# A change to a kernel

A Trainium2 kernel in raw Bass. Each change is traced through the code before it is run; then its result is given, and at the end why.

## The inputs

From the reference program:

~~~python
D_MODEL = 1024
BATCH = 1
SEQ = 512
DEPTH = 1
GDN_HEADS = 8
GDN_HEAD_DIM = 128
GDN_WIDTH = GDN_HEADS * GDN_HEAD_DIM
GDN_CHUNK = 64
CONV_K = 5
DIL_GROUPS = ((128, 1), (512, 4), (2048, 16))
DIL_N_GROUPS = 3
DIL_HEADS_PER_GROUP = 4
DIL_HEADS = DIL_N_GROUPS * DIL_HEADS_PER_GROUP
DIL_HEAD_DIM = 128
DIL_WIDTH = DIL_HEADS * DIL_HEAD_DIM
DIL_OUT_WIDTH = DIL_HEADS_PER_GROUP * DIL_HEAD_DIM
DIL_BLOCK = 64
REL_BUCKETS = 32
REL_MAX_DIST = 1024
D_FF = 4 * D_MODEL
EPS = 1e-6
NEG = -1e30
C_QA = 0
C_KA = C_QA + GDN_WIDTH
C_VA = C_KA + GDN_WIDTH
C_ZA = C_VA + GDN_WIDTH
C_AF = C_ZA + GDN_WIDTH
C_AB = C_AF + GDN_HEADS
C_BF = C_AB + GDN_HEADS
C_BB = C_BF + GDN_HEADS
C_QB = C_BB + GDN_HEADS
C_KB = C_QB + DIL_WIDTH
C_VB = C_KB + DIL_WIDTH
C_GA = C_VB + DIL_WIDTH
C_GB = C_GA + D_MODEL
IN_COLS = C_GB + D_MODEL
GRID_W = 64
HEAD_DIM = 64
RWKV_HEADS = 8
RWKV_WIDTH = RWKV_HEADS * HEAD_DIM
DECAY_RANK = 64
ICLR_RANK = 64
GATE_RANK = 128
NA_HEADS = 8
N_GROUPS = 4
def setup_inputs(seed=0):
    out = dict(first_inputs(seed))
    for name, value in second_inputs(seed + 1).items():
        if name != "x":
            out[name + "_2"] = value
    return out
def setup_inputs(seed=0):
    import zlib
    import numpy as np
    out = dict(_drawn_inputs(seed))
    spreads = {}
    factors = {'norm1_g_2': 5.305,
     'w_up_f_2': 3.574,
     'w_up_b_2': 3.596,
     'k_a_2': 2.777,
     'lnx_g_2': 64.0,
     'lnx_b_2': 64.0,
     'q_gain_2': 25.886,
     'k_gain_2': 27.119,
     'rpb_2': 31.662,
     'b_gate_2': 25.955,
     'norm2_g_2': 11.932,
     'b_router_group_2': 64.0,
     'b_router_expert_2': 28.2,
     'k_k_2': 7.341}
    for name, (base, spread) in spreads.items():
        noise = np.random.default_rng([zlib.crc32(name.encode()), seed]).standard_normal(out[name].shape)
        drawn = base * np.exp(spread * noise) if base else spread * noise
        out[name] = __import__('jax').numpy.asarray(drawn.astype(out[name].dtype))
    for name, factor in factors.items():
        out[name] = (out[name] * factor).astype(out[name].dtype)
    return out
~~~

## The kernel

This version passes the check below. Parts that the changes do not touch are left out, as marked.

~~~python
import math
from contextlib import ExitStack, contextmanager
from collections import namedtuple
import numpy as np
import concourse.bass as bass
from concourse import mybir
F32 = mybir.dt.float32
F32R = mybir.dt.float32r
ALU = mybir.AluOpType
ACT = mybir.ActivationFunctionType
AX = mybir.AxisListType.X
U32 = mybir.dt.uint32
ds = bass.ds
P = 128
T = 512
NT = T // P
D = 1024
KT = D // P
EPS = 1e-6
NEG = -1e30
CLIP = 0.0
GH, GD = 8, 128
# ... lines 23 to 30 left out
LINES, LINE = 9, 2 * P - 1
# ... lines 32 to 35 left out
NAROW, NAR = 64, 8
NEXP, NGRP, DE = 32, 4, 256
# ... lines 38 to 105 left out
    def link(self, ins):
        self.n += 1
        ins.then_inc(self.sem, 1)
        self.eng.wait_ge(self.sem, self.n)
# ... lines 110 to 113 left out
class Phase:
# ... lines 115 to 127 left out
    def sb(self, name, shape, dt=F32):
        return self.ctx.enter_context(self.nc.sbuf_tensor(f"{self.name}_{name}", shape, dt))
    def banks(self, n=8):
        return [self.ctx.enter_context(self.nc.psum_tensor(f"{self.name}_bank{i}", [P, 512], F32)) for i in range(n)]
# ... lines 132 to 140 left out
def norm_phase(nc, G, name, gain, first=None, gains=None, parts=None, early=()):
    with Phase(nc, name, "gain_in const_in set_ bsq broot x_ready xsq xroot h_ready turned parted early_in chain") as ph:
# ... lines 143 to 149 left out
        bank = ph.banks()
# ... lines 151 to 168 left out
        def _(act):
# ... lines 170 to 184 left out
            def take(t):
                for half in range(2):
                    act.wait_ge(s.turned, 2 * t + half + 1)
                    dst = (G.hT[:] if parts is None else parts[0][:])[:, 4 * half:4 * half + 4, t * P:(t + 1) * P]
# ... lines 189 to 268 left out
def attention_phase(nc, G, w_in, rel_bias, hot, band, lines_dram, early):
    W9, CH = 9, 10
    with Phase(nc, "att", "small line_mm lines_ready lines_out toep h_h h_l hi lo proj copied logits logits_taken "
# ... lines 272 to 286 left out
        bank = ph.banks()
        block = ph.block()
        LW = LINE + 1
# ... lines 290 to 318 left out
        def _(pool):
            for r in range(DHG * W9):
# ... lines 321 to 330 left out
                if 5 <= r < 5 + DHG:
# ... lines 332 to 334 left out
                    src = bass.AP(tensor=lines_dram.tensor, offset=lines_dram.offset + h * LINES * LW,
# ... lines 336 to 338 left out
        def _(pe):
            def chunk(i, c):
# ... lines 341 to 343 left out
                dst = bank[g % 2]
# ... lines 345 to 413 left out
        def _(act):
# ... lines 415 to 426 left out
            def copy(i, c):
# ... lines 428 to 431 left out
                src = bank[g % 2]
# ... lines 433 to 534 left out
def products(pe, bank, left, right, pairs, start=True, stop=True):
    for n, (l, r) in enumerate(pairs):
        pe.matmul(bank, left(0, l), right(0, r), start=(start and n == 0), stop=False)
        pe.matmul(bank, left(0, l), right(1, r), start=False, stop=False)
        ins = pe.matmul(bank, left(1, l), right(0, r), start=False, stop=(stop and n == len(pairs) - 1))
# ... lines 540 to 545 left out
def gdn_phase(nc, G, w_in, dt_row, alog_row, convw, norm_col, hh, hl, gc_dram, nt_dram, inv_dram, early, gate_cols):
    with Phase(nc, "gdn", "small h_h h_l ab abs_ sc1 sc2 sc3 gd cum cums expd gt turned gts gc_out gcb hi lo proj conv sq vs zs "
# ... lines 548 to 581 left out
        bank = ph.banks()
        block = ph.block()
        xr, yr, hr = (a.rearrange("p a b -> p (a b)") for a in (G.X[:], G.Y[:], G.hT[:]))
        TW = xr.rearrange("p (b m n c) -> p b m n c", b=2, m=4, n=NT)
# ... lines 586 to 614 left out
        def _(sp):
# ... lines 616 to 624 left out
            def decay_rows(h):
# ... lines 626 to 628 left out
                src = bass.AP(tensor=gc_dram.tensor, offset=gc_dram.offset + h * 16 * P, ap=[[0, P], [1, 16 * P]])
# ... lines 630 to 636 left out
            for p in periods:
# ... lines 638 to 641 left out
                if h is not None:
# ... lines 643 to 645 left out
                    for b in range(NBLK):
                        c0 = slice(b * HB, (b + 1) * HB)
                        src = NTm[c0, h % 2].rearrange("p d n c -> p (d n) c")
# ... lines 649 to 654 left out
                if h is not None:
# ... lines 656 to 665 left out
                    for b in range(NBLK):
                        c0 = slice(b * HB, (b + 1) * HB)
                        dst = TW[c0, h % 2].rearrange("p m n c -> p (m n) c")
                        sp.dma_start(dst[:, :, c0], inv_rows[(b % 2) * 4 + b // 2]).then_inc(s.inv_in, 16)
# ... lines 670 to 678 left out
            sp.wait_ge(s.o, GH - 1)
            for dst, view in early:
                sp.dma_start(dst, view).then_inc(s.gate_in, 16)
            sp.wait_ge(s.gate_in, 16 * len(early))
        @block.gpsimd
        def _(pool):
            c = Chain(pool, s.pchain)
            def lower(r):
                if r < nblocks:
                    pool.wait_ge(s.hi, r + 1)
                    pool.tensor_tensor(ws[:, r % 2, 1], raw[r], ws[:, r % 2, 0], ALU.subtract).then_inc(s.lo, 1)
            def solve(h, between=None):
                pool.wait_ge(s.nt_out, 128 * (h + 1))
                pool.tensor_tensor(NTm[:, h % 2, 0], NTm[:, h % 2, 0], NTm[:, h % 2, 1], ALU.add).then_inc(s.nadd, 1)
                X = XX[:, 0]
# ... lines 694 to 755 left out
        def _(pe):
# ... lines 757 to 761 left out
            def fill(g, n):
                for _ in range(n):
                    if g is None or not todo:
                        return
                    b, k = todo.pop(0)
                    if k == 0:
                        pe.wait_ge(s.lo, 4 * g + b + 1)
                        if b == 0 and g:
                            pe.wait_ge(s.conv, 3 * g)
                        elif b == 1 and g:
                            pe.wait_ge(s.zs, g)
                        elif g == GH:
                            pe.wait_ge(s.gs, b - 1)
                        elif b >= 2:
                            pe.wait_ge(s.conv, 3 * g + b - 1)
                    if g == 0 and b == 0:
                        pe.wait_ge(s.h_l, k + 1)
                    ins = products(pe, bank[b % 2][:, :], lambda part, k: ws[:, b % 2, part, k, :], lambda part, k: (hh, hl)[part][:, k, :],
                                   [(k, k)], start=(k == 0), stop=(k == KT - 1))
                    if k == KT - 1:
                        ins.then_inc(s.proj, 1)
# ... lines 783 to 802 left out
            def squares(h):
# ... lines 804 to 809 left out
                pe.matmul(bank[4][:, :], G.c("ones"), sq[:, 0, :], start=True, stop=True).then_inc(s.ssq, 1)
                pe.wait_ge(s.sq, 2 * h + 2)
                pe.matmul(bank[5][:, :], G.c("ones"), sq[:, 1, :], start=True, stop=True).then_inc(s.ssq, 1)
            def norm(j):
                pe.wait_ge(s.osq, j + 1)
                if j + 2 < GH:
                    pe.wait_ge(s.rnl, 2 * (j + 2) + 1)
                else:
                    pe.wait_ge(s.r, 6 * (j + 1))
                pe.matmul(bank[4][:, :], G.c("ones"), osqb[:, :], start=True, stop=True).then_inc(s.oss, 1)
# ... lines 820 to 846 left out
            def chain(i, h, g):
                b = i % 2
                for st in range(NT):
                    if st:
# ... lines 851 to 855 left out
                        fill(g, 2 - st % 2)
# ... lines 857 to 870 left out
                    fill(g, 1 + st % 2)
# ... lines 872 to 889 left out
                    fill(g, 2 - st % 2)
# ... lines 891 to 895 left out
            for p in periods:
                i, h, g = stages(p)
                if p == GH - 1:
                    g = GH
                todo = list(project(g)) if g is not None else []
                if p == -2:
                    fill(g, 16)
# ... lines 903 to 905 left out
                    pe.matmul(bank[3][:, 64:128], G.c("ones"), gd, start=True, stop=True).then_inc(s.cum, 1)
                    fill(g, 8)
                    pe.wait_ge(s.gt, 1)
                    pe.transpose(bank[4][:, 0:P], gt[:].rearrange("p h m d n -> p (h m d n)"), G.c("ident")).then_inc(s.turned, 1)
                    fill(g, 8)
# ... lines 911 to 916 stand in the diff
                    yz_mm(i, 0)
                    fill(g, 1)
                else:
# ... lines 920 to 926 stand in the diff
                    x_mm(i, 1)
                    fill(g, 3)
                if i is not None:
                    yz_mm(i, 1)
                if h is not None:
                    gram_kq(h)
                fill(g, 4)
# ... lines 934 to 937 left out
                fill(g, 3)
# ... lines 939 to 942 left out
                fill(g, 2)
                if i is not None:
                    chain(i, h, g)
                fill(g, 32)
        @block.scalar
        def _(act):
            c = Chain(act, s.achain)
            def higher(r):
                if r < nblocks:
                    act.wait_ge(w_ready[r % 2], 16 * (r // 2) + 16)
                    if r >= 2:
                        act.wait_ge(s.proj, r - 1)
                    act.activation(ws[:, r % 2, 0], raw[r], ACT.Copy).then_inc(s.hi, 1)
            def silu(g, b):
# ... lines 957 to 959 left out
                else:
                    c.link(act.activation(cv[:, b, :], cv[:, b, :], ACT.Silu))
                    act.activation(sq[:, b, :], cv[:, b, :], ACT.Square).then_inc(s.sq, 1)
# ... lines 963 to 965 left out
            def gate(u):
                act.wait_ge(s.proj, 4 * GH + u + 1)
# ... lines 968 to 973 left out
            for k in range(KT):
                act.activation(hh[:, k, :], G.hT[:, k, :], ACT.Copy).then_inc(s.h_h, 1)
                if k == 3:
                    higher(0)
            for p in periods:
                i, h, g = stages(p)
                if g is not None:
                    higher(4 * g + 1)
                elif p == GH - 2:
                    higher(4 * GH + 1)
# ... lines 984 to 992 left out
                if 0 <= p - 1 < GH:
                    act.wait_ge(s.o, p)
                    act.activation(osqb[:], bank[6][:, :], ACT.Square).then_inc(s.osq, 1)
# ... lines 996 to 1007 left out
                if 0 <= p - 1 < GH:
# ... lines 1009 to 1014 left out
                if g is not None:
                    higher(4 * g + 2)
# ... lines 1017 to 1021 left out
                    act.wait_ge(s.vtr, h + 1)
                    act.activation(vtok[:, h % 2], four(bank[7]), ACT.Copy).then_inc(s.vtok, 1)
                if g is not None:
                    silu(g, 0)
                    higher(4 * g + 3)
                if p == GH - 1:
# ... lines 1028 to 1035 stand in the diff
                    take_u(i, 1)
                if p == -2:
                    act.wait_ge(s.cums, 2)
                    act.activation(smv[K_NEG], smv[K_GC], ACT.Exp).then_inc(s.expd, 1)
                    act.activation(smv[K_EGL], smv[K_EGL], ACT.Exp)
                    act.activation(smv[K_ESUM], smv[K_ESUM], ACT.Exp).then_inc(s.expd, 1)
                if g is not None:
                    higher(4 * g + 4)
# ... lines 1044 to 1049 left out
                if p == GH - 1:
# ... lines 1051 to 1057 left out
        def _(dve):
# ... lines 1059 to 1078 left out
            def decays(h):
                dve.wait_ge(s.gcb, 16 * (h + 1))
                for d in range(2):
                    for n in range(NT):
                        ins = dve.scalar_tensor_tensor(Dx[:, d, n, :], gcB[:, 0, d, n * P:(n + 1) * P], sm[:, h, K_GC, d, n:n + 1], neg[:, d, :],
                                                       ALU.subtract, ALU.add)
# ... lines 1085 to 1088 left out
            def take_yz(i, l):
# ... lines 1090 to 1093 left out
                if l < 2:
                    c.link(dve.tensor_tensor(N, N, four(bank[3]), ALU.subtract))
                    dve.tensor_tensor(A, N, over4(G.c("ma", l * P, (l + 1) * P)), ALU.mult).then_inc(s.an, 1)
                dve.tensor_tensor(C, C, four(bank[2]), ALU.subtract).then_inc(s.ct, 1)
# ... lines 1098 to 1148 left out
            for k in range(KT):
                dve.wait_ge(s.h_h, k + 1)
                dve.tensor_tensor(hl[:, k, :], G.hT[:, k, :], hh[:, k, :], ALU.subtract).then_inc(s.h_l, 1)
# ... lines 1152 to 1171 left out
            for p in periods:
                i, h, g = stages(p)
                todo = [(g, b, tap) for b in range(3) for tap in (2, 0, 1, 3, 4)] if g is not None else []
                if p == -2:
# ... lines 1176 to 1181 left out
                    dve.tensor_tensor(smv[K_EGL], tot, smv[K_GC], ALU.subtract).then_inc(s.cums, 1)
# ... lines 1183 to 1218 left out
def merge_phase(nc, G, name, w_a, w_b, wg_dram, cols, w_out, gate_bias, parts, gate_room, ready, rooms):
    ka, kb = w_a.shape[0] // P, w_b.shape[0] // P
    with Phase(nc, name, "o_h o_l gate_h gate_l a_h a_l b_h b_l gate_mm a_mm b_mm sig part mixed bias_in next_in") as ph:
# ... lines 1222 to 1229 left out
        bank = ph.banks()
# ... lines 1231 to 1282 left out
        def _(pool):
            def low_gate(q, n):
                u = unit(q, n)
                pool.wait_ge(s.gate_h, u + 1)
                pool.tensor_tensor(wgs[:, u % 3, 1], wg[n], wgs[:, u % 3, 0], ALU.subtract).then_inc(s.gate_l, 1)
            def low_branches(q):
                pool.wait_ge(s.a_h, q + 1)
                pool.tensor_tensor(was[:, 1], wa[q % 2], was[:, 0], ALU.subtract).then_inc(s.a_l, 1)
                pool.wait_ge(s.b_h, q + 1)
                pool.tensor_tensor(wbs[:, 1], wb[:, q % 2], wbs[:, 0], ALU.subtract).then_inc(s.b_l, 1)
# ... lines 1293 to 1404 left out
def out_phase(nc, G, name, w_out, rows, gain, ms, out_room, branch_gain=None, parts=None, first_up=None, rows_dram=None, router=None):
    with Phase(nc, name, "w_h w_l m_h m_l done bsq mean broot gain_in x_ready xsq xroot h_ready turned parted up_in up_h up_l "
# ... lines 1407 to 1412 left out
        bank = ph.banks()
# ... lines 1414 to 1421 left out
        if router is not None:
            w_route, bias_row, lg = router
# ... lines 1424 to 1494 left out
        def _(act):
# ... lines 1496 to 1505 left out
            def squares(t):
                act.wait_ge(s.x_ready, t + 1)
                act.activation(h[:, t, :], G.X[:, t, :], ACT.Square, accum_out=ss[:, 3, t:t + 1]).then_inc(s.xsq, 1)
                act.wait_ge(s.xsq, t + 1)
                act.activation(ss[:, 4, t:t + 1], ss[:, 3, t:t + 1], ACT.Sqrt, bias=G.eps[:, 0:1], scale=1.0 / D).then_inc(s.xroot, 1)
            def take(t):
                for half in range(2):
                    act.wait_ge(s.turned, 2 * t + half + 1)
                    dst = (G.hT[:] if parts is None else parts[0][:])[:, 4 * half:4 * half + 4, t * P:(t + 1) * P]
                    act.activation(dst, four(bank[2 * t + half]), ACT.Copy).then_inc(s.parted, 1)
# ... lines 1516 to 1548 left out
        def _(pool):
            for k in range(KT):
                pool.wait_ge(s.w_h, k + 1)
                pool.tensor_tensor(ws[:, k, 1], wr[:, out_room[k % 4], :], ws[:, k, 0], ALU.subtract).then_inc(s.w_l, 1)
# ... lines 1553 to 1556 left out
        def _(dve):
# ... lines 1558 to 1595 left out
            for k in range(KT):
                dve.wait_ge(s.m_h, k + 1)
                dve.tensor_tensor(ms[:, k, 1], G.mT[:, k, :], ms[:, k, 0], ALU.subtract).then_inc(s.m_l, 1)
# ... lines 1599 to 1628 left out
def ffn_phase(nc, G, groups, view_up, view_down, hh, hl, wu, wus0, gains, gain_rows):
    with Phase(nc, "ff", "up_in down_in up_h up_l down_h down_l up relu square he_h he_l down added gain_in") as ph:
# ... lines 1631 to 1635 left out
        bank = ph.banks()
        block = ph.block()
        last = groups // 2 - 1
        he, rl = G.hT[:, 0:2, :], G.hT[:, 2:4, :]
        wus = ((wus0[:, :, 0, 0:DE], wus0[:, :, 1, 0:DE]), (wus1[:, 0], wus1[:, 1]))
        @block.sync
        def _(sp):
# ... lines 1643 to 1649 left out
            with sp.Fori(0, last) as i:
# ... lines 1651 to 1662 left out
        def _(pool):
            def low_up(i, j):
                pool.wait_ge(s.up_h, i * 2 + (j + 1))
                pool.tensor_tensor(wus[j][1], wu[:], wus[j][0], ALU.subtract).then_inc(s.up_l, 1)
            def low_down(i, j):
                pool.wait_ge(s.down_h, i * 2 + (j + 1))
                pool.tensor_tensor(wds[:, j, 1], wd[:], wds[:, j, 0], ALU.subtract).then_inc(s.down_l, 1)
# ... lines 1670 to 1672 left out
            with pool.Fori(0, last) as i:
# ... lines 1674 to 1677 left out
            low_down(last, 1)
        @block.tensor
        def _(pe):
            def up(i, j):
                pe.wait_ge(s.up_l, i * 2 + (j + 1))
                for f in range(2):
                    pe.wait_ge(s.relu, (i * 2 + j) * 2 + (f + 1))
# ... lines 1685 to 1687 left out
            def down(i, j):
                pe.wait_ge(s.down_l, i * 2 + (j + 1))
                pe.wait_ge(s.he_l, i * 2 + (j + 1))
# ... lines 1691 to 1697 left out
            with pe.Fori(0, last) as i:
# ... lines 1699 to 1702 left out
            up(last, 1)
            down(last, 0)
            down(last, 1)
        @block.scalar
        def _(act):
            act.sem_inc(s.relu, 4)
            def high_up(i, j):
                act.wait_ge(s.up_in, i * 32 + (j * 16 + 16))
                if not (isinstance(i, int) and i == 0):
# ... lines 1712 to 1714 left out
            def high_down(i, j):
                act.wait_ge(s.down_in, i * 32 + (j * 16 + 16))
                if not (isinstance(i, int) and i == 0):
                    act.wait_ge(s.down, i * 16 + 8 * (j - 1))
                act.activation(wds[:, j, 0], wd[:], ACT.Copy).then_inc(s.down_h, 1)
            def units(i, j):
                for f in range(2):
                    act.wait_ge(s.up, (i * 2 + j) * 2 + (f + 1))
# ... lines 1723 to 1728 stand in the diff
                act.activation(hes[:, j, 0], he, ACT.Copy).then_inc(s.he_h, 1)
            act.sem_inc(s.up_h, 1)
            high_up(0, 1)
            high_down(0, 0)
            units(0, 0)
# ... lines 1734 to 1738 left out
            with act.Fori(1, last) as i:
# ... lines 1740 to 1744 left out
                high_down(i + 1, 0)
            units(last, 0)
            high_down(last, 1)
            units(last, 1)
        @block.vector
# ... lines 1750 to 1760 stand in the diff
                for o in range(8):
                    y = G.Y[:, o // 2, (o % 2) * 512:(o % 2 + 1) * 512]
                    dve.wait_ge(s.down, (i * 2 + j) * 8 + (o + 1))
                    if isinstance(i, int) and i == 0 and j == 0:
                        dve.tensor_copy(y, bank[4 + o % 4][:, :]).then_inc(s.added, 1)
# ... lines 1766 to 1774 left out
            with dve.Fori(1, last) as i:
# ... lines 1776 to 1779 left out
            hidden(last, 1)
            add(last, 0)
            add(last, 1)
HALF = 64
OVER = 16
# ... lines 1785 to 1791 stand in the diff
        def tile(offset, *shape):
            flat = room[:, offset:offset + math.prod(shape)]
# ... lines 1794 to 1802 stand in the diff
        steps = ph.sb("steps", [P, 2, MORE])
        seven2 = ph.sb("seven2", [P, 2 * NT, MORE])
        es = ph.sb("es", [P, OVER])
        twice = ph.sb("twice", [P, PAIRS])
        bank = ph.banks(3)
        block = ph.block()
        @block.sync
        def _(sp):
            for q in range(3):
                load_experts(sp, weights, q, q)
# ... lines 1813 to 1827 stand in the diff
        @block.scalar
        def _(act):
            act.wait_ge(s.dif, 1)
            act.activation(w4[:, 1], w4[:, 1], ACT.Exp).then_inc(s.e1, 1)
            act.wait_ge(s.dif, 2)
            act.activation(c1[:, 6], c1[:, 6], ACT.Exp).then_inc(s.e2, 1)
        @block.vector
        def _(dve):
# ... lines 1836 to 1928 stand in the diff
        n = 2 * (q % 3) + e
        eng.dma_start(w.wgu[:, q % 3, e, 0], w.gate[2 * pair + e]).then_inc(w.g_ready[n], 16)
        eng.dma_start(w.wgu[:, q % 3, e, 1], w.up[2 * pair + e]).then_inc(w.u_ready[n], 16)
        eng.dma_start(w.wd[:, q % 3, e], w.down[2 * pair + e]).then_inc(w.dn_ready[n], 16)
def moe_phase(nc, G, weights, rows, expert, rows_dram, y_dram):
    with Phase(nc, "moe", "turned hg_in act_s hid turned2 heT gu down y0 y1") as ph:
# ... lines 1935 to 1937 left out
        bank = ph.banks()
# ... lines 1939 to 1941 left out
        sl, he = (hT[:, 2 * D + n * 2 * DE:2 * D + (n + 1) * 2 * DE].rearrange("p (j f) -> p j f", j=2) for n in range(2))
# ... lines 1943 to 1945 left out
        order = [0, 1, 2] + [n for m in range(6) for n in (NEXP // 2 + m, 3 + 2 * m, 4 + 2 * m)]
        pair_of = order + [NEXP // 2 + 6, NEXP // 2 - 1, NEXP // 2 + 7]
        buf_of = [q % 3 for q in range(PAIRS)]
        use_of = [q // 3 for q in range(PAIRS)]
        @block.sync
        def _(sp):
            views = {}
            def gate_up(q):
                b, pair = buf_of[q], pair_of[q]
                sp.wait_ge(s.gu, q - 2)
                for e in range(2):
                    if pair < NEXP // 2:
                        g, u, d = (w[2 * pair + e] for w in weights[0:3])
                        skip = {}
                    else:
                        slot = 2 * (pair - NEXP // 2) + e
                        x = sp.value_load(expert[0:1, slot:slot + 1], min_val=0, max_val=NEXP - 1)
# ... lines 1963 to 1975 left out
            for q in range(3, PAIRS):
                if q + 1 < PAIRS:
# ... lines 1978 to 1980 left out
        def _(pool):
            for q in range(PAIRS):
# ... lines 1983 to 2046 left out
        def _(act):
# ... lines 2048 to 2078 left out
            for j in range(2):
                act.wait_ge(y_out[j], 16 * (PAIRS // 2))
        @block.vector
        def _(dve):
            def hidden(q):
# ... lines 2084 to 2087 left out
                dve.tensor_tensor(he[:, j, :], sl[:, j, :], bank[2 + j][:, DE:2 * DE], ALU.mult).then_inc(s.hid, 1)
# ... lines 2089 to 2135 left out
def grid_attention_phase(nc, G, w_in, rpb, gains, hh, hl, x_dram, early):
    PAIR, UNITS = 4, 8
    with Phase(nc, "na", "toep small hi lo proj copied sqd ssq lnd rn qk vtr vtok masked logits taken negmax expd "
# ... lines 2139 to 2153 left out
        bank = ph.banks()
# ... lines 2155 to 2160 left out
        last = 3 * PAIR
        @block.sync
        def _(sp):
# ... lines 2164 to 2170 left out
            def rows(i):
                for h in (2 * i, 2 * i + 1):
                    for half in range(2):
                        src = bass.AP(tensor=rpb.tensor, offset=rpb.offset + (h * 15 + 1 - half) * 127, ap=[[1, 64], [127, 14], [1, 64]])
                        sp.dma_start(bias[64 * half:64 * half + 64, h], src).then_inc(toep[i], 16)
# ... lines 2176 to 2184 left out
            for dst, view in early:
                sp.dma_start(dst, view).then_inc(s.early_in, 16)
# ... lines 2187 to 2194 left out
        def _(pe):
            todo = []
            def fill(n):
                for _ in range(n):
                    if not todo:
                        return
                    i, b, k = todo.pop(0)
                    r = 3 * i + b
                    if k == 0:
                        pe.wait_ge(s.lo, r + 1)
                        if b == 0 and i:
                            pe.wait_ge(s.vtok, i)
                        elif b == 1 and i:
                            pe.wait_ge(s.lnd, 2 * i)
                        elif b == 2:
                            pe.wait_ge(s.lnd, 2 * i + 1)
                    ins = products(pe, bank[b % 2][:, :], lambda part, k: ws[:, r % 2, part, k, :], lambda part, k: (hh, hl)[part][:, k, :],
                                   [(k, k)], start=(k == 0), stop=(k == KT - 1))
                    if k == KT - 1:
                        ins.then_inc(s.proj, 1)
# ... lines 2215 to 2276 left out
        def _(act):
            c = Chain(act, s.achain)
            def higher(r):
                if r < last:
                    act.wait_ge(w_ready[r % 2], 16 * (r // 2) + 16)
                    if r >= 2:
                        act.wait_ge(s.proj, r - 1)
                    act.activation(ws[:, r % 2, 0], wr[:, r % 2], ACT.Copy).then_inc(s.hi, 1)
# ... lines 2285 to 2350 left out
        def _(dve):
            c = Chain(dve, s.chain)
            def unit_q(i):
                dve.wait_ge(s.rn, 2 * i + 1)
                dst = qz[:, i % 2].rearrange("p e (r c) -> p e r c", c=NAROW)
                src, by = (a.rearrange("p (r c) -> p r c", c=NAROW)[:, :, ::-1] for a in (raw[:, 0, :], rn[:, 0, :]))
# ... lines 2357 to 2390 left out
            def take_out(i):
                dve.wait_ge(s.out, UNITS * (i + 1))
                src = bank[7][:, :].rearrange("p (r c) -> p r c", c=NAROW)[:, :, ::-1]
# ... lines 2394 to 2417 left out
def rwkv_phase(nc, G, w_in, A, hh, hl, ob_dram, nt_dram, inv_dram, early, gate_cols, gate_bias):
    HR, PAIR, LORA = 64, 4, 3
    with Phase(nc, "rw", "w_in small set_ spill hi lo proj mid shift th up lwa sg af cum ex sq ssq rnl rn ar bz gr_n ntm nt_out nt_in "
# ... lines 2421 to 2436 left out
        RV = ph.sb("RV", [P, 2, NT, P])
        TT = ph.sb("TT", [P, 4, 2, NT, P])
# ... lines 2439 to 2455 left out
        bank = ph.banks()
        block = ph.block()
        xr, hr = (a.rearrange("p a b -> p (a b)") for a in (G.X[:], G.hT[:]))
        GA = xr[:, 0:2048].rearrange("p (e d n c) -> p e d n c", e=2, d=2, n=NT)
        NN = xr[:, 2048:4096].rearrange("p (d e n c) -> p d e n c", d=2, e=2, n=NT)
# ... lines 2461 to 2470 left out
        A_, R_ = range(2)
# ... lines 2472 to 2484 left out
        def flat(a):
            return a.rearrange("p n c -> p (n c)")
        def wide(bank_):
            return bank_[:, :].rearrange("p (n c) -> p n c", n=NT)
# ... lines 2489 to 2507 left out
        def _(sp):
# ... lines 2509 to 2526 left out
            for p in periods:
                i, g = stages(p)
                if g is not None:
# ... lines 2530 to 2532 left out
                    for b in range(NBLK):
                        c0 = slice(b * HB, (b + 1) * HB)
                        src = NN[c0].rearrange("p d e n c -> p (d e n) c")
# ... lines 2536 to 2549 left out
                    for b in range(NBLK):
                        c0 = slice(b * HB, (b + 1) * HB)
                        dst = TT[c0].rearrange("p m e n c -> p (m e n) c")
# ... lines 2553 to 2562 left out
        def _(pool):
# ... lines 2564 to 2574 left out
            def mask_b(i, l):
                mask = G.c("ma", l * P, (l + 1) * P) if l < 2 else G.c("geh")
# ... lines 2577 to 2579 left out
            def solve(g):
                X = XX[:, 0]
# ... lines 2582 to 2632 left out
        def _(pe):
            todo = []
            def fill(n):
                for _ in range(n):
                    if not todo:
                        return
                    q, k = todo.pop(0)
                    if k == 0:
                        pe.wait_ge(s.lo, q + 1)
                        if q >= first_gate + 2:
                            pe.wait_ge(s.gs, q - first_gate - 1)
                        elif q >= 2:
                            pe.wait_ge(s.shift, q - 1)
                        g = (q - LORA) // 3
                        if g > 0 and (q - LORA) % 3 == 0 and q <= first_gate:
                            pe.wait_ge(s.tok, 7 * g)
                            pe.wait_ge(s.vb, g)
                    ins = products(pe, bank[q % 2][:, :], lambda part, k: ws[:, q % 2, part, k, :], lambda part, k: (hh, hl)[part][:, k, :],
                                   [(k, k)], start=(k == 0), stop=(k == KT - 1))
                    if k == KT - 1:
                        ins.then_inc(s.proj, 1)
# ... lines 2654 to 2738 left out
            def job(g, t):
# ... lines 2740 to 2750 left out
                elif t < 5:
# ... lines 2752 to 2754 left out
                    for n in range(NT):
                        for e in range(2):
                            src = (Bz(d, e) if t < 2 else Kz[:, d, e])[:, n * P:(n + 1) * P]
# ... lines 2758 to 2922 left out
        def _(act):
            def higher(q):
                if q < nblocks:
                    act.wait_ge(s.w_in, 16 * q + 16)
                    if q >= 2:
                        act.wait_ge(s.proj, q - 1)
                    act.activation(ws[:, q % 2, 0], raw[q] if q < 2 else wr[:], ACT.Copy).then_inc(s.hi, 1)
# ... lines 2930 to 2945 left out
            def square(g):
# ... lines 2947 to 2960 left out
            def take(g, t):
                act.wait_ge(s.job, 7 * g + t + 1)
                src = four(bank[(g + t) % 2])
# ... lines 2964 to 2967 left out
                dst = (tk[:, 0, 0], tk[:, 1, 0], vtok[:], tk[:, 0, 1], tk[:, 1, 1], RV[:, 0], RV[:, 1])[t]
# ... lines 2969 to 3063 left out
        def _(dve):
            c = Chain(dve, s.chain)
            def neighbours(q):
                dve.wait_ge(s.mid, q + 1)
                dst, src = goal(q), bank[q % 2]
# ... lines 3069 to 3102 left out
            def scales(g):
                b = g % 2
                last = [ft[:, b, d, R_].rearrange("p (n c) -> p n c", n=NT)[:, :, (P - 1, 0)[d]:(P, 1)[d]] for d in range(2)]
                dve.tensor_tensor(sc[:, b, 0, 0:3].unsqueeze(2), last[0][:, 0:3], emid[:, 0, 1:4].unsqueeze(2), ALU.mult)
                c.link(dve.tensor_tensor(sc[:, b, 1, 1:4].unsqueeze(2), last[1][:, 1:4], emid[:, 1, 0:3].unsqueeze(2), ALU.mult))
            def systems(g, e):
                for d in range(2):
                    m = 2 * e + d
                    dve.wait_ge(s.gr_n, 4 * g + m + 1)
                    src = four(bank[(g % 2, 7, 1 - g % 2, g % 2)[m]])
# ... lines 3113 to 3288 left out
def branches(nc, G, n):
    with nc.sbuf_tensor(f"obT{n}", [P, NT, T], F32) as G.obT, nc.sbuf_tensor(f"oaT{n}", [P, KT, T], F32) as G.oaT:
        yield
def build(nc, A, out):
    lines_dram = nc.dram_tensor("bias_lines", (4, LINES * (LINE + 1)), F32, kind="Internal").ap()
    rows_dram = nc.dram_tensor("token_rows", (T, D), F32, kind="Internal").ap()
    gc_dram = nc.dram_tensor("decay_rows", (P, P), F32, kind="Internal").ap()
# ... lines 3296 to 3302 left out
    with ExitStack() as ctx:
        G = Shared()
        G.const = ctx.enter_context(nc.sbuf_tensor("const", [P, NCONST], F32))
        G.X = ctx.enter_context(nc.sbuf_tensor("X", [P, NT, D], F32))
        G.hT = ctx.enter_context(nc.sbuf_tensor("hT", [P, KT, T], F32))
        G.c = lambda n, a=0, b=None: G.const[:, CC[n][0] + a:CC[n][0] + (CC[n][1] if b is None else b)]
        G.eps = ctx.enter_context(nc.sbuf_tensor("eps", [P, 4], F32))
        G.Y = ctx.enter_context(nc.sbuf_tensor("Y", [P, NT, D], F32))
        G.mT = G.Y[:].rearrange("p t (a c) -> p (t a) c", a=2)
# ... lines 3312 to 3319 left out
        with nc.sbuf_tensor("obT1", [P, NT, T], F32) as G.obT:
# ... lines 3321 to 3323 left out
            with nc.sbuf_tensor("oaT1", [P, KT, T], F32) as G.oaT, nc.sbuf_tensor("hh1", [P, KT, T], F32R) as hh, \
                    nc.sbuf_tensor("hl1", [P, KT, T], F32R) as hl:
# ... lines 3326 to 3332 left out
        with nc.sbuf_tensor("split1", [P, KT, 2, T], F32R) as ms, nc.sbuf_tensor("hh3", [P, KT, T], F32R) as hh, \
# ... lines 3334 to 3355 left out
        place = ctx.enter_context(nc.sbuf_tensor("place", [P, NT, 2], U32))
        weight = ctx.enter_context(nc.sbuf_tensor("weight", [P, NT, 2], F32))
# ... lines 3358 to 3385 left out
~~~

## The check

Each version is built for the chip and then run in the instruction-level simulator with its race detector on. The run must end, and the outputs must be finite and agree with the reference within bounds. A version can fail by a data race, a semaphore race, a deadlock, NaN or inf, wrong values, a read of memory that it has not written, or a refusal by the build. The simulator fills memory that was never written with NaN and refuses most reads of bytes that still belong to an earlier tile.

## Change 1, to the kernel above

~~~diff
--- before.py
+++ after.py
@@ -911,6 +911,9 @@
                     continue
                 if h is not None:
                     squares(h)
+                if p == GH - 1:
+                    norm(p - 1)
+                    fill(g, 10)
                 if i is not None:
                     x_mm(i, 0)
                     fill(g, 2)
@@ -920,7 +923,7 @@
                     fill(g, 4)
                 if h is not None:
                     gram_kk(h)
-                if 0 <= p - 1 < GH:
+                if 0 <= p - 1 < GH and p != GH - 1:
                     norm(p - 1)
                 fill(g, 1)
                 if i is not None:
@@ -1028,8 +1031,8 @@
                     gate(0)
                     higher(4 * GH + 2)
                     gate(1)
+                    higher(4 * GH + 3)
                     take_u(i, 0)
-                    higher(4 * GH + 3)
                     take_u(i, 1)
                 elif i is not None:
                     take_u(i, 0)
@@ -1723,6 +1726,11 @@
                     if not (isinstance(i, int) and i == 0 and j == 0):
                         act.wait_ge(s.square, (i * 2 + j) * 2 + (f - 1))
                     act.activation(rl[:, f, :], bank[2 * j + f][:, :], ACT.Relu).then_inc(s.relu, 1)
+                for f in range(2):
+                    act.wait_ge(s.relu, (i * 2 + j) * 2 + (f + 1 + 4))
+                    if f == 0 and not (isinstance(i, int) and i == 0 and j == 0):
+                        act.wait_ge(s.he_l, i * 2 + j)
+                    act.activation(he[:, f, :], rl[:, f, :], ACT.Square).then_inc(s.square, 1)
                 act.wait_ge(s.square, (i * 2 + j) * 2 + 2)
                 if not (isinstance(i, int) and i == 0):
                     act.wait_ge(s.down, i * 16 + 8 * (j - 1))
@@ -1750,11 +1758,6 @@
         def _(dve):
             dve.sem_inc(s.added, 4)
             def hidden(i, j):
-                for f in range(2):
-                    dve.wait_ge(s.relu, (i * 2 + j) * 2 + (f + 1 + 4))
-                    if f == 0 and not (isinstance(i, int) and i == 0 and j == 0):
-                        dve.wait_ge(s.he_l, i * 2 + j)
-                    dve.tensor_tensor(he[:, f, :], rl[:, f, :], rl[:, f, :], ALU.mult).then_inc(s.square, 1)
                 dve.wait_ge(s.he_h, i * 2 + (j + 1))
                 dve.tensor_tensor(hes[:, j, 1], he, hes[:, j, 0], ALU.subtract).then_inc(s.he_l, 1)
             def add(i, j):
@@ -1785,7 +1788,7 @@
 PAIRS = (NEXP + OVER) // 2
 MORE = 7
 def router_phase(nc, G, lg, rows, expert, place, weight, weights):
-    NR = NGRP + NEXP
+    NR, PAD, ROUND = NGRP + NEXP, 16, 8388608.0
     with Phase(nc, "rt", "dif e1 e2 picked counted sel listed chain") as ph:
         s = ph.s
         room = G.Y[:].rearrange("p t d -> p (t d)")
@@ -1794,9 +1797,9 @@
             names = "abc"[:len(shape)]
             return flat.rearrange(f"p ({' '.join(names)}) -> p {' '.join(names)}", **dict(zip(names, shape)))
         R1, w32, past = tile(0, 2, NT, P), tile(1024, 5, NT, NEXP), tile(1664, OVER, NEXP)
-        S1, S2, odd = tile(2176, 2, NT, PAIRS), tile(2368, 2 * NT, PAIRS), tile(2560, 2 * NT, PAIRS)
-        both, cnt = tile(3184, NT, NEXP), tile(3312, NT, NEXP)
-        ne, seven = tile(3440, 6, NEXP), tile(3632, NEXP, MORE)
+        S1 = tile(2176, 2, NT, PAIRS)
+        both = tile(3184, NT + 1, NEXP)
+        sums, seven = tile(3440, 2, PAD + NEXP), tile(3632, NEXP, MORE)
         w4 = ph.sb("w4", [P, 4, NT, NGRP])
         c1 = ph.sb("c1", [P, 10, NT])
         pos = ph.sb("pos", [P, 8, 2, NT])
@@ -1813,15 +1816,14 @@
         @block.tensor
         def _(pe):
             pe.wait_ge(s.picked, 1)
-            for t in range(NT):
-                for u in range(t + 1):
-                    pe.matmul(bank[1][:, t * NEXP:(t + 1) * NEXP], G.c("lt" if u == t else "ones"), both[:, u, :],
-                              start=(u == 0), stop=(u == t))
+            pe.matmul(bank[1][:, 0:(NT + 1) * NEXP], G.c("lt"), both[:].rearrange("p t e -> p (t e)"), start=True, stop=False)
             for u in range(NT):
-                ins = pe.matmul(bank[1][:, NT * NEXP:(NT + 1) * NEXP], G.c("ones"), both[:, u, :], start=(u == 0), stop=(u == NT - 1))
+                ins = pe.matmul(bank[1][:, (u + 1) * NEXP:(NT + 1) * NEXP].rearrange("p (t e) -> p t e", e=NEXP), G.c("ones"),
+                                both[:, u, :].unsqueeze(1).to_broadcast([P, NT - u, NEXP]), start=False, stop=(u == NT - 1))
             ins.then_inc(s.counted, 1)
-            pe.wait_ge(s.sel, 1)
             for m in range(2 * NT):
+                if m % NT == 0:
+                    pe.wait_ge(s.sel, m // NT + 1)
                 ins = pe.matmul(bank[2][:, 0:PAIRS], R1[:, m // NT, m % NT, :], S1[:, m // NT, m % NT, :],
                                 start=(m == 0), stop=(m == 2 * NT - 1))
             ins.then_inc(s.listed, 1)
@@ -1836,93 +1838,89 @@
             c = Chain(dve, s.chain)
             def wide(col, n):
                 return col.unsqueeze(2).to_broadcast([P, NT, n])
-            def first_max(x, n, value, mask, work):
+            def first_max(x, n, value, index_of, mask, work):
                 index = G.c("idx", 0, n).unsqueeze(1).to_broadcast([P, NT, n])
                 c.link(dve.tensor_reduce(value, x, AX, ALU.max))
                 c.link(dve.tensor_tensor(work, x, wide(value, n), ALU.is_equal))
                 c.link(dve.tensor_tensor(work, work, index, ALU.mult))
-                c.link(dve.tensor_reduce(c1[:, 9], work, AX, ALU.max))
-                c.link(dve.tensor_tensor(mask, work, wide(c1[:, 9], n), ALU.is_equal))
+                c.link(dve.tensor_reduce(index_of, work, AX, ALU.max))
+                c.link(dve.tensor_tensor(mask, work, wide(index_of, n), ALU.is_equal))
+            g, e = lg[:, :, 0:NGRP], lg[:, :, NGRP:NR]
+            first_max(g, NGRP, c1[:, 0], c1[:, 9], w4[:, 0], w4[:, 2])
+            dve.memset(both[:, NT], 0.0)
+            c.link(dve.tensor_scalar(w4[:, 3], w4[:, 0], -NEG, NEG, ALU.mult, ALU.add))
+            el = w32[:, 1]
+            eg, lim = (x.rearrange("p t (g e) -> p t g e", g=NGRP) for x in (el, e))
+            c.link(dve.tensor_tensor(eg, lim, w4[:, 0].unsqueeze(3).to_broadcast([P, NT, NGRP, NEXP // NGRP]), ALU.mult))
+            c.link(dve.tensor_tensor(eg, eg, w4[:, 3].unsqueeze(3).to_broadcast([P, NT, NGRP, NEXP // NGRP]), ALU.add))
+            first_max(el, NEXP, c1[:, 3], pos[:, 6, 0], w32[:, 2], w32[:, 4])
+            c.link(dve.scalar_tensor_tensor(el, w32[:, 2], NEG, el, ALU.mult, ALU.add))
+            first_max(el, NEXP, c1[:, 4], pos[:, 6, 1], w32[:, 3], w32[:, 4])
+            mk = w32[:, 2:4]
+            dve.tensor_tensor(both[:, 0:NT], mk[:, 0], mk[:, 1], ALU.add).then_inc(s.picked, 1)
+            dve.tensor_tensor(w4[:, 1], g, wide(c1[:, 0], NGRP), ALU.subtract).then_inc(s.dif, 1)
+            dve.tensor_tensor(c1[:, 6], c1[:, 4], c1[:, 3], ALU.subtract).then_inc(s.dif, 1)
+            dve.memset(sums[:, :, 0:PAD], 0.0)
+            dve.tensor_scalar(pos[:, 6], pos[:, 6], -1.0, 64.0, ALU.mult, ALU.add)
             dve.tensor_scalar(steps[:, 0], G.c("iota", 0, MORE), float(HALF), float(HALF), ALU.mult, ALU.add)
             dve.tensor_scalar(steps[:, 1], G.c("iota", 0, MORE), float(HALF), float(HALF + 1), ALU.mult, ALU.add)
             c.link(dve.tensor_scalar(twice[:], G.c("iota", 0, PAIRS), 2.0, None, ALU.mult))
-            g, e = lg[:, :, 0:NGRP], lg[:, :, NGRP:NR]
-            first_max(g, NGRP, c1[:, 0], w4[:, 0], w4[:, 2])
-            dve.tensor_tensor(w4[:, 1], g, wide(c1[:, 0], NGRP), ALU.subtract).then_inc(s.dif, 1)
-            dve.wait_ge(s.e1, 1)
-            c.link(dve.tensor_reduce(c1[:, 1], w4[:, 1], AX, ALU.add))
-            c.link(dve.reciprocal(c1[:, 2], c1[:, 1]))
-            em, el = w32[:, 0], w32[:, 1]
-            for q in range(NGRP):
-                ins = dve.tensor_scalar(em[:, :, 8 * q:8 * q + 8], w4[:, 0, :, q:q + 1].to_broadcast([P, NT, 8]), 1.0, None, ALU.mult)
-            c.link(ins)
-            c.link(dve.tensor_tensor(el, e, em, ALU.mult))
-            c.link(dve.tensor_scalar(em, em, -NEG, NEG, ALU.mult, ALU.add))
-            c.link(dve.tensor_tensor(el, el, em, ALU.add))
-            first_max(el, NEXP, c1[:, 3], w32[:, 2], w32[:, 4])
-            c.link(dve.tensor_scalar(em, w32[:, 2], NEG, None, ALU.mult))
-            c.link(dve.tensor_tensor(el, el, em, ALU.add))
-            first_max(el, NEXP, c1[:, 4], w32[:, 3], w32[:, 4])
-            dve.tensor_tensor(c1[:, 6], c1[:, 4], c1[:, 3], ALU.subtract).then_inc(s.dif, 1)
-            dve.wait_ge(s.e2, 1)
-            c.link(dve.tensor_scalar(c1[:, 7], c1[:, 6], 1.0, None, ALU.add))
-            c.link(dve.reciprocal(c1[:, 7], c1[:, 7]))
-            c.link(dve.tensor_tensor(weight[:, :, 0], c1[:, 7], c1[:, 2], ALU.mult))
-            dve.tensor_tensor(weight[:, :, 1], weight[:, :, 0], c1[:, 6], ALU.mult)
-            mk = (w32[:, 2], w32[:, 3])
-            dve.tensor_tensor(both[:], mk[0], mk[1], ALU.add).then_inc(s.picked, 1)
             dve.wait_ge(s.counted, 1)
-            c.link(dve.tensor_copy(cnt[:], bank[1][:, 0:NT * NEXP].rearrange("p (t e) -> p t e", t=NT)))
-            c.link(dve.tensor_copy(ne[:, 0], bank[1][:, NT * NEXP:(NT + 1) * NEXP]))
-            c.link(dve.tensor_tensor(seven[:], ne[:, 0].unsqueeze(2).to_broadcast([P, NEXP, MORE]),
+            cnt = bank[1][:, 0:NT * NEXP].rearrange("p (t e) -> p t e", t=NT)
+            total = bank[1][:, NT * NEXP:(NT + 1) * NEXP]
+            c.link(dve.tensor_tensor(seven[:], total.unsqueeze(2).to_broadcast([P, NEXP, MORE]),
                                      steps[:, 1].unsqueeze(1).to_broadcast([P, NEXP, MORE]), ALU.is_ge))
-            c.link(dve.tensor_reduce(ne[:, 1], seven[:], AX, ALU.add))
-            c.link(dve.tensor_copy(ne[:, 3], ne[:, 1]))
-            src, dst = 3, 4
+            c.link(dve.tensor_reduce(sums[:, 0, PAD:PAD + NEXP], seven[:], AX, ALU.add))
             for m in range(5):
-                sh = 1 << m
-                c.link(dve.tensor_copy(ne[:, dst, 0:sh], ne[:, src, 0:sh]))
-                c.link(dve.tensor_tensor(ne[:, dst, sh:NEXP], ne[:, src, sh:NEXP], ne[:, src, 0:NEXP - sh], ALU.add))
-                src, dst = dst, src
-            last = ne[:, src]
-            c.link(dve.tensor_tensor(ne[:, 5], last, ne[:, 1], ALU.subtract))
-            for q in range(2):
-                for what, table in ((0, cnt[:]), (1, ne[:, 5].unsqueeze(1).to_broadcast([P, NT, NEXP])),
-                                    (6, G.c("iota", 0, NEXP).unsqueeze(1).to_broadcast([P, NT, NEXP]))):
-                    c.link(dve.tensor_tensor(w32[:, 4], mk[q], table, ALU.mult))
-                    c.link(dve.tensor_reduce(pos[:, what, q, :], w32[:, 4], AX, ALU.add))
+                src, dst, at = sums[:, m % 2], sums[:, 1 - m % 2], PAD - (1 << m)
+                c.link(dve.tensor_tensor(dst[:, PAD:PAD + NEXP], src[:, PAD:PAD + NEXP], src[:, at:at + NEXP], ALU.add))
+            last, ahead = sums[:, 1, PAD:PAD + NEXP], sums[:, 1, PAD - 1:PAD - 1 + NEXP]
+            flat = w32[:, 0:2].rearrange("p q t e -> p (q t) e")
+            for what in range(2):
+                if what == 0:
+                    c.link(dve.tensor_tensor(w32[:, 0:2], mk, cnt.unsqueeze(1).to_broadcast([P, 2, NT, NEXP]), ALU.mult))
+                else:
+                    c.link(dve.tensor_tensor(flat, mk.rearrange("p q t e -> p (q t) e"),
+                                             ahead.unsqueeze(1).to_broadcast([P, 2 * NT, NEXP]), ALU.mult))
+                c.link(dve.tensor_reduce(pos[:, what].rearrange("p q t -> p (q t)"), flat, AX, ALU.add))
             at = pos[:, 0].rearrange("p q t -> p (q t)")
             c.link(dve.tensor_tensor(seven2[:], at.unsqueeze(2).to_broadcast([P, 2 * NT, MORE]),
                                      steps[:, 0].unsqueeze(1).to_broadcast([P, 2 * NT, MORE]), ALU.is_ge))
             c.link(dve.tensor_reduce(pos[:, 2].rearrange("p q t -> p (q t)"), seven2[:], AX, ALU.add))
-            c.link(dve.scalar_tensor_tensor(pos[:, 4], pos[:, 2], -float(HALF), pos[:, 0], ALU.mult, ALU.add))
-            c.link(dve.tensor_scalar(pos[:, 3], pos[:, 2], 1.0, None, ALU.is_ge))
+            dve.scalar_tensor_tensor(pos[:, 4], pos[:, 2], -float(HALF), pos[:, 0], ALU.mult, ALU.add)
+            dve.tensor_scalar(pos[:, 3], pos[:, 2], 1.0, None, ALU.is_ge)
             c.link(dve.tensor_tensor(pos[:, 5], pos[:, 1], pos[:, 2], ALU.add))
-            c.link(dve.tensor_scalar(pos[:, 5], pos[:, 5], float(NEXP - 1), None, ALU.add))
-            c.link(dve.tensor_tensor(pos[:, 5], pos[:, 5], pos[:, 6], ALU.subtract))
+            c.link(dve.scalar_tensor_tensor(pos[:, 5], pos[:, 5], float(NEXP - 1), pos[:, 6], ALU.add, ALU.subtract))
             c.link(dve.tensor_tensor(pos[:, 5], pos[:, 5], pos[:, 3], ALU.mult))
             c.link(dve.tensor_tensor(pos[:, 5], pos[:, 5], pos[:, 6], ALU.add))
-            c.link(dve.scalar_tensor_tensor(pos[:, 3], pos[:, 5], float(HALF), pos[:, 4], ALU.mult, ALU.add))
-            dve.tensor_copy(place[:].rearrange("p t q -> p q t"), pos[:, 3])
-            c.link(dve.tensor_tensor(S2[:], pos[:, 5].rearrange("p q t -> p (q t)").unsqueeze(2).to_broadcast([P, 2 * NT, PAIRS]),
-                                     twice[:].unsqueeze(1).to_broadcast([P, 2 * NT, PAIRS]), ALU.subtract))
+            dve.scalar_tensor_tensor(pos[:, 3], pos[:, 5], float(HALF), pos[:, 4], ALU.mult, ALU.add)
+            c.link(dve.tensor_scalar(pos[:, 7], pos[:, 5], -0.5, 0.5, ALU.add, ALU.mult))
+            c.link(dve.tensor_scalar(pos[:, 7], pos[:, 7], ROUND, None, ALU.add))
+            c.link(dve.tensor_scalar(pos[:, 1], pos[:, 7], -ROUND, 2.0, ALU.add, ALU.mult))
+            dve.scalar_tensor_tensor(pos[:, 0], pos[:, 1], -float(HALF), pos[:, 3], ALU.mult, ALU.add)
             s1 = S1[:].rearrange("p q t c -> p (q t) c")
-            c.link(dve.tensor_scalar(odd[:], S2[:], 1.0, None, ALU.is_equal))
-            c.link(dve.tensor_scalar(s1, S2[:], 0.0, None, ALU.is_equal))
-            c.link(dve.tensor_tensor(s1, s1, odd[:], ALU.add))
-            c.link(dve.tensor_reduce(pos[:, 7].rearrange("p q t -> p (q t)"), odd[:], AX, ALU.add))
-            c.link(dve.scalar_tensor_tensor(pos[:, 4], pos[:, 7], float(HALF), pos[:, 4], ALU.mult, ALU.add))
+            c.link(dve.tensor_tensor(s1, pos[:, 1].rearrange("p q t -> p (q t)").unsqueeze(2).to_broadcast([P, 2 * NT, PAIRS]),
+                                     twice[:].unsqueeze(1).to_broadcast([P, 2 * NT, PAIRS]), ALU.is_equal))
+            dve.tensor_tensor(S1[:], S1[:], G.c("tok", 0, NT).unsqueeze(1).unsqueeze(3).to_broadcast([P, 2, NT, PAIRS]), ALU.mult)
             for q in range(2):
-                for t in range(NT):
-                    ins = dve.tensor_scalar(R1[:, q, t, :], G.c("iota"), pos[:, 4, q, t:t + 1], G.c("tok", t, t + 1), ALU.is_equal, ALU.mult)
-            ins.then_inc(s.sel, 1)
+                dve.tensor_tensor(R1[:, q], G.c("iota").unsqueeze(1).to_broadcast([P, NT, P]),
+                                  pos[:, 0, q].unsqueeze(2).to_broadcast([P, NT, P]), ALU.is_equal).then_inc(s.sel, 1)
             c.link(dve.tensor_tensor(past[:], last.unsqueeze(1).to_broadcast([P, OVER, NEXP]),
                                      G.c("iota", 0, OVER).unsqueeze(2).to_broadcast([P, OVER, NEXP]), ALU.is_le))
             c.link(dve.tensor_reduce(es[:], past[:], AX, ALU.add))
             dve.tensor_scalar(expert[:, 0:OVER], es[:], float(NEXP - 1), None, ALU.min)
             dve.tensor_scalar(expert[:, OVER:2 * OVER], es[:], float(NEXP), None, ALU.is_lt)
+            dve.wait_ge(s.e1, 1)
+            c.link(dve.tensor_reduce(c1[:, 1], w4[:, 1], AX, ALU.add))
+            dve.reciprocal(c1[:, 2], c1[:, 1])
+            dve.wait_ge(s.e2, 1)
+            c.link(dve.tensor_scalar(c1[:, 7], c1[:, 6], 1.0, None, ALU.add))
+            c.link(dve.reciprocal(c1[:, 7], c1[:, 7]))
             dve.wait_ge(s.listed, 1)
             dve.tensor_copy(rows[:], bank[2][:, 0:PAIRS])
+            c.link(dve.tensor_tensor(weight[:, :, 0], c1[:, 7], c1[:, 2], ALU.mult))
+            dve.tensor_tensor(weight[:, :, 1], weight[:, :, 0], c1[:, 6], ALU.mult)
+            dve.tensor_copy(place[:].rearrange("p t q -> p q t"), pos[:, 3])
 Weights = namedtuple("Weights", "gate up down wgu wd g_ready u_ready dn_ready")
 def load_experts(eng, w, q, pair):
     for e in range(2):
~~~

### Trace

**1. Hunks in order.**
- gdn, tensor queue: at p = 7, `norm(6)` and `fill(g, 10)` move ahead of `x_mm(i, 0)`. Touches banks 4, 0, 1 and waits on semaphores osq, r, lo, conv, zs.
- gdn, later line: the old `norm` place skips p = 7.
- gdn, scalar queue: `higher(35)` goes before `take_u(i, 0)`.
- ffn: the square moves from Vector to Scalar and writes `he`.
- router tiles: `both` has 5 rows, `sums` replaces `ne`, and `S2`, `odd`, `cnt` go.
- router tensor: counts are formed by 5 matmuls in bank 1; `sel` is waited at 1 and 2.
- router vector: rewritten throughout.

**2. `norm(6)` early.** It waits osq >= 7 and, since 6+2 is not below 8, r >= 42. Could `x_mm(7, 0)` own bank 4? The old order ran that product first and then let `norm` overwrite bank 4 under these same two waits, neither of which names an i = 7 reader. Bank 4 is then likely not the product's live output. Scalar lines 984 to 992 ahead of it are left out, so a wait there on i = 7 work cannot be excluded.

**3. Fill counts at p = 7.** The new ten products are b = 0, k = 0..7 and b = 1, k = 0, 1.
- b = 0 needs lo 33 and conv 24; b = 1 needs lo 34 and zs 8.
- lo 34 needs hi 34, from `higher(4 * GH + 1)`, issued on Scalar at p = 6 with proj >= 32. All 32 head blocks are over by then if g is p + 2. The Pool call of `lower(33)` is left out.
- Next fills: 2 (12), 1 (13), 1 (14), 3 (17). Index 16 is b = 2, k = 0: lo 35 and gs 1. Scalar gives these by `gate(0)` (proj 33, product 7) and `higher(34)`.
- Then 4 (21), 3 (24), 2: index 24 is b = 3, k = 0, needing lo 36 and gs 2, before `chain`.

Does Scalar reach `higher(35)` in time? It follows `gate(1)`, which needs proj 34 (product 15), and now precedes both `take_u` calls. The tensor queue therefore no longer needs a `take_u` for it. `higher(35)` overwrites `ws[:, 1, 0]` only after proj >= 34, which is the end of block 33's reads.

**4. ffn square on Scalar.** With unit u = 2i + j, Relu f waits square >= 2u + f - 1. For u = 1, f = 0 that is 1, already issued by Scalar itself in unit 0. The square waits relu >= 2u + f + 5 (preset 4), so the same-engine read-after-write has a semaphore. For u = 0 these are 5 and 6. The overwrite of `he` waits he_l >= u, meaning Vector's read in `hidden(u-1)` ended, and that needed he_h u, so Scalar's own copy ended too.

Is there a cycle? At the tail Vector runs `hidden(u)`, then `add(u-1)`; the middle of its loop is left out. `hidden(u-1)` follows at worst `add(u-3)`, whose products need he_l of u - 3 only. The last unit has the same form. Scalar may read and write SBUF fp32 and Square is an activation function, so the operands are legal.

**5. Router space.** In floats of a 4096-float row: R1 0–1024, w32 to 1664, past to 2176, S1 2176–2368, both 3184–3344, sums 3440–3536, seven 3632–3856. No overlap.

**6. Bank 1 counts.** The first matmul, start=True, writes 160 columns with `lt`; row 4 of `both` is the memset zero, which comes before the picked increment on Vector's strict FIFO. u = 0 adds ones·both[0] to tiles 1..4 (4 = NT - 0), u = 1 to tiles 2..4, u = 3 to tile 4. Tile t holds lt·both[t] plus all earlier tiles, and tile 4 holds the total. Does a later write lose the partial sums? Here, by "PSUM — Partial Sum Buffer", only the start matmul clears bits, over the bank, and the others add where a bit is set; every column was written first. `stop` has no effect on hardware by that page. 160 columns fit one bank, and the step-0 dim is on a read.

**7. Masks.** w4[:, 3] = mask·1e30 - 1e30 gives 0 or -1e30; slot 3 of 4 is free. `eg` is e·mask plus that, as before. The second pick adds NEG at the first choice. pos[:, 6, q] takes the winning index value and becomes 64 - it. This equals the expert only if `idx` is 64 - n; the constant's line is left out.

**8. Prefix sum.** `at` is 15, 14, 12, 8, 0. The last trip (m = 4) reads sums[0][0:32], whose first 16 are memset, and writes sums[1][16:48]. `ahead` is columns 15..46, with 15 zero in both halves: the exclusive sum. Both memsets precede many linked instructions.

**9. Slot arithmetic.** pos5 = k: the expert, or 31 + ahead + pos2. pos7 = k/2 - 0.25, then + 2^23.
- k = 1: 0.25 rounds to 0. k = 47: 23.25 gives 23. k = 46: 22.75 gives 23.
- Is k = 0 safe? 8388607.75 lies where the spacing is 0.5, a tie between .5 and 8388608; the even one is 8388608, giving 0.

The rounded sum is stored before ROUND is taken off. pos1 = 2·floor(k/2), and pos0 = pos3 - 64·pos1 is the row in the pair, the old pos4 + 64·odd. The final pos3 is read by `place` and nothing rewrites it.

**10. Ordering of unlinked writes.** pos3 and pos4 are followed by links before use. pos0 is followed by the linked `s1`. S1·tok precedes the sel increments; R1[0] gives sel 1, R1[1] gives sel 2, and the tensor queue waits for each before m = 0 and m = 4. tok moved from R1 to S1, so the product is the same. w4[:, 1] and c1[:, 6] go to Scalar after dif 1 and 2 and are read after e1 and e2.

**11. Operand legality.** `cnt` and `total` are the only PSUM inputs of their instructions, which keeps the one-PSUM-input rule. Three free dims appear in `eg`, the `cnt` product and S1·tok. "DVE: scalar operands, raw-bit mode, write accounting and state across instructions" names three 3-D patterns for the tensor-tensor layout, which fits. Vector reads bank 1 only after counted, while the tensor queue writes bank 2, so no bank is shared.

**12. Weighing.** No printed line gives a fault. Among what remains open and unseen are Pool's place for `lower(33)`, the Scalar lines before osq, and the `idx` constant. Ranked by first met, a hang at p = 7 would precede wrong expert numbers. The riskiest new access is the overwrite of `he` by Scalar, closed by `act.wait_ge(s.he_l, i * 2 + j)`. The forecast is a pass.

Verdict before the run: it passes the check (chance of passing: 80 in 100).

### Result

The version passed the check. It also gave the right result on a Trainium2 chip.

## Why change 1 passed

A near version deadlocked:

~~~text
DeadlockException: Deadlock detected!
simulate(): machine quiescent with 10 timeline(s) still parked — deadlock:
  Core 0: PL waits for ACT, ACT waits for PE, PE waits for PL.
  The program has branches, so an instruction said to be still to come may never run.
  Core 0: PL is stuck at I-3436 (TensorTensor, kernel.py:689): gdn_hi (Sem117) is 35 and must be >= 36. ACT I-6073 (Activation, kernel.py:958) would add 1, but comes 3 instructions after I-6068, where ACT is stuck.
[cut]
~~~

From that version to this one:

~~~diff
--- before.py
+++ after.py
@@ -1032,6 +1032,6 @@
                     higher(4 * GH + 2)
                     gate(1)
+                    higher(4 * GH + 3)
                     take_u(i, 0)
-                    higher(4 * GH + 3)
                     take_u(i, 1)
                 elif i is not None:
~~~

The easiest place to break is the gdn period p = 7. The added `fill(g, 10)` starts the products early: the printed fills before `chain(i, h, g)` now issue 10+2+1+1+3+4+3+2 = 26 products instead of 16. Product index 24 is b = 3, k = 0. It waits `pe.wait_ge(s.lo, 4 * g + b + 1)`, that is lo 36, while the `chain` matmuls are still unissued. Pool gives lo 36 only after hi 36, and hi 36 comes from `higher(4 * GH + 3)` on Scalar. That call now stands before `take_u(i, 0)` and needs only its weights and proj 34, which is reached at index 15.

The near version has `take_u(i, 0)` first. Its message shows Pool at gdn_hi 35, needing 36. The Scalar instruction that would add 1, I-6073, lies 3 instructions after I-6068, where Scalar is stuck on PE, and PE waits for Pool. I-6068 is likely the wait in `take_u(i, 0)` for a product behind PE's lo 36 wait; the message names neither. The rule comes from the code and the message: each queue is in order, so an increment must not stand behind a wait that needs it. With 16 products, index 24 fell inside or after `chain`, so by the printed fills the old order did not meet this wait before `chain`.

The trace in hindsight. The forecast was right. Step 3 decided it: it placed index 24 before `chain`, with lo 36, and saw that `higher(35)` no longer sits behind a `take_u`. Step 12 named the `he` overwrite as the riskiest access instead; the near run points to step 3's place.

Step 4 is false in "need he_l of u - 3 only": `down` also waits `pe.wait_ge(s.down_l, i * 2 + (j + 1))`.

Steps resting on left-out lines: step 2 (bank 4's owner, the Scalar lines before osq), step 3 (Pool's place for `lower(33)`), step 4 (Vector's loop) and step 7 (the `idx` constant). The pass settles these for the simulator, and the separate chip run gave the right result.

To carry over. When matmuls are moved ahead on one in-order queue, find each product whose wait now comes before other work, and check that none of the engines giving its operand puts an increment it needs behind a wait on the work delayed.
